# A change to a kernel

A Trainium2 kernel in raw Bass. Each change is traced through the code before it is run; then its result is given, and at the end why.

## The inputs

From the reference program:

~~~python
D_MODEL = 2048
BATCH = 1
SEQ = 256
DEPTH = 1
CTX_LEN = 256
GRID_W = 64
GLA_HEADS = 4
GLA_V_WIDTH = D_MODEL // 2
GLA_K_WIDTH = GLA_V_WIDTH // 2
GLA_HEAD_K = GLA_K_WIDTH // GLA_HEADS
GLA_HEAD_V = GLA_V_WIDTH // GLA_HEADS
GLA_GATE_RANK = 16
GLA_GATE_TEMP = 16.0
GLA_CHUNK = 64
HY_WIDTH = D_MODEL // 2
HY_EMB_DIM = 33
HY_FILTER_HIDDEN = 64
HY_N_INNER = 2
HY_FAST_DECAY = 0.3
HY_SLOW_DECAY = 1.5
HY_DECAY_TARGET = 1e-2
FFN_HIDDEN = ((8 * D_MODEL // 3 + 255) // 256) * 256
NORM_EPS = 1e-6
IN_SIZES = (GLA_K_WIDTH, GLA_K_WIDTH, GLA_V_WIDTH, GLA_GATE_RANK, GLA_GATE_RANK,
            GLA_V_WIDTH, 3 * HY_WIDTH, 2 * D_MODEL)
IN_WIDTH = sum(IN_SIZES)
IN_OFFSETS = tuple(sum(IN_SIZES[:i + 1]) for i in range(len(IN_SIZES) - 1))
CTX_COL_START = IN_SIZES[0]
CTX_COL_END = sum(IN_SIZES[:5])
kernel_name = "hybrid_gla_hyena_dit_layer"
~~~

The reference program's inputs, by name, type and shape:

~~~text
x: float32 [1, 256, 2048]
c: float32 [1, 2048]
ctx: float32 [1, 256, 2048]
c_ctx: float32 [2048]
w_ada: float32 [1, 2048, 12288]
b_ada: float32 [1, 12288]
norm_pre_mix: float32 [1, 2048]
norm_post_mix: float32 [1, 2048]
norm_pre_ffn: float32 [1, 2048]
norm_post_ffn: float32 [1, 2048]
w_in: float32 [1, 2048, 10272]
gla_wg_f: float32 [1, 16, 512]
gla_bg_f: float32 [1, 512]
gla_wg_b: float32 [1, 16, 512]
gla_bg_b: float32 [1, 512]
gla_norm: float32 [1, 256]
hy_short_w: float32 [1, 3, 3072]
hy_short_b: float32 [1, 3072]
hy_emb_w: float32 [1, 33, 64]
hy_emb_b: float32 [1, 64]
hy_mlp_w: float32 [1, 2, 64, 64]
hy_mlp_b: float32 [1, 2, 64]
hy_freq: float32 [1, 3, 64]
hy_out_w: float32 [1, 64, 2048]
hy_skip: float32 [1, 1024]
p_gla: float32 [1, 1024, 2048]
p_hy: float32 [1, 1024, 2048]
w_out: float32 [1, 2048, 2048]
ffn_gate: float32 [1, 2048, 5632]
ffn_up: float32 [1, 2048, 5632]
ffn_down: float32 [1, 5632, 2048]
~~~

## The kernel

This version passes the check below. Parts that the changes do not touch are left out, as marked.

~~~python
import math
from contextlib import ExitStack
import numpy as np
import concourse.bass as bass
from concourse import mybir
D, SEQ, CTX = 2048, 256, 256
HEADS, DK, DV, RANK = 4, 128, 256, 16
KW_, VW_ = HEADS * DK, HEADS * DV
CHUNK, TEMP = 64, 16.0
HY, EMB, HID = 1024, 33, 64
FFN = 5632
EPS = 1e-6
P = 128
KD = D // P
C_Q, C_K, C_V, C_LR = 0, KW_, 2 * KW_, 2 * KW_ + VW_
C_G = C_LR + 2 * RANK
C_ZH = C_G + VW_
C_MG = C_ZH + 3 * HY
K_ID, K_ONE, K_TRI, K_TRC, K_REL, K_FWD = 0, 128, 256, 640, 896, 1408
K_SEL = K_FWD + 1024
K_END = K_SEL + 32
def layer(nc, x, c, ctxt, c_ctx, w_ada, b_ada, n_pre_mix, n_post_mix, n_pre_ffn, n_post_ffn, w_in,
# ... lines 23 to 27 left out
    MUL, ADD, SUB = ALU.mult, ALU.add, ALU.subtract
    es = ExitStack()
    with es:
        def sem(name):
            return es.enter_context(nc.semaphore(name))
        KB = 1024
        O_RAW, O_HI, O_A2, O_ACC, O_GB = 0, 32 * KB, 48 * KB, 56 * KB, 64 * KB
        O_HX, O_RC, O_M, O_C = 72 * KB, 104 * KB, 136 * KB, 192 * KB
        O_COL = O_C + K_END * 4
# ... lines 37 to 40 left out
        es.enter_context(nc.sbuf_tensor("arena", [P, ARENA], u8))
        BASE = nc.sbuf_base - ARENA
        def at(name, off, shape, dt=f32):
            return nc.alloc_sbuf_tensor_at(name, shape, dt, offset=BASE + off)
# ... lines 45 to 51 left out
        hxc = at("hxc", O_HX, [P, 2, KD, 512], f32r)
        hx, hc = hxc[:, 0], hxc[:, 1]
        ada_raw = [at(f"ada_raw{i}", O_M + o * KB, [P, 4, 512]) for i, o in enumerate((0, 8, 48))]
        kvp = at("kvp", O_A2, [P, 12, 512])
        win = at("win", O_HX + 8 * KB, [P, 2, HY])
# ... lines 57 to 60 left out
        kk = at("kk", O_RC + 16 * KB, [P, 2, 2, HY])
        toks = at("toks", O_M + 16 * KB, [P, 4, D])
        outw = at("outw", O_RC + 24 * KB, [HID, D])
        modrow = at("modrow", O_EVC, [P, 512])
        lrq = at("lrq", O_EVC, [P, 512])
        lrw = at("lrw", O_C + K_TRI * 4, [P, KD, 32])
        hdn = at("hdn", O_C + K_TRI * 4 + 2048, [HID, 2, 256])
# ... lines 68 to 73 stand in the diff
        mlpw = at("mlpw", O_RAW + 5 * KB + 256, [HID, 2, HID])
        vrow1 = at("vrow1", O_RAW + 8 * KB, [P, P])
# ... lines 76 to 91 left out
        ssq = at("ssq", O_RC + 28 * KB, [P, HEADS, SEQ])
# ... lines 93 to 113 left out
        pa = at("pa", O_M + 38 * KB, [P, 2, SEQ])
# ... lines 115 to 126 left out
        cp = at("cp", O_C, [P, K_END])
        col1 = at("col1", O_COL, [P, P])
        col2 = at("col2", O_COL + 512, [P, 112])
        modc = at("modc", O_COL + 960, [P, 6, KD])
# ... lines 131 to 133 left out
        st = at("st", O_COL + 1472, [P, 40])
        eps = at("eps", O_COL + 1632, [P, 1])
# ... lines 136 to 145 left out
        ps = es.enter_context(nc.psum_tensor("ps", [P, 4096], f32))
        def bank(b, n=1):
            return ps[:, 512 * b:512 * (b + n)]
        def halves(b, part):
            return bank(b, 2).rearrange("p (t h n) -> p t h n", t=2, h=2)[:, :, part, :]
        kk_dram = nc.dram_tensor("kk_dram", [P, 4 * HY], f32, kind="Internal").ap()
# ... lines 152 to 158 stand in the diff
        ada_in = [sem(f"ada_in{i}") for i in range(3)]
        ada_mm, ada_rows = sem("ada_mm"), sem("ada_rows")
        ada_cols, ada_mod = sem("ada_cols"), sem("ada_mod")
# ... lines 162 to 169 stand in the diff
        hi_done, lo_done, mm_done = sem("hi_done"), sem("lo_done"), sem("mm_done")
        ev_act, ev_dve, gate_done = sem("ev_act"), sem("ev_dve"), sem("gate_done")
        x_sem = {e: sem(f"step_{e}") for e in "pda"}
        a2_in = [sem(f"a2_in{i}") for i in range(2)]
        a2_done = sem("a2_done")
        s_wgz, s_kks, s_kkl, s_inv = sem("s_wgz"), sem("s_kks"), sem("s_kkl"), sem("s_inv")
        s_row = [sem(f"s_row{i}") for i in range(4)]
        s_x1 = sem("s_x1")
        j_act, j_dve, j_pe = sem("j_act"), sem("j_dve"), sem("j_pe")
        j_cols, j_mod, j_x, w_half = sem("j_cols"), sem("j_mod"), sem("j_x"), sem("w_half")
# ... lines 180 to 188 left out
        c_act, c_dve, c_pe = sem("c_act"), sem("c_dve"), sem("c_pe")
        NKV = 24
        GROUPS = ([("q", i, 4) for i in range(2)] + [("g", i, 4) for i in range(4)]
# ... lines 192 to 194 left out
        UNITS = [(None, "kv", u % 3, u // 3, False) for u in range(NKV)]
# ... lines 196 to 201 left out
        N_GRP = {kind: [n for n, gr in enumerate(GROUPS) if gr[0] == kind] for kind, _, _ in GROUPS}
        def last_unit(n):
# ... lines 204 to 210 stand in the diff
            return 3 + u % 5 if u < NKV else u % RING
        def arrival(u):
# ... lines 213 to 215 left out
        def banks_of(n):
            kind, i, _ = GROUPS[n]
# ... lines 218 to 234 stand in the diff
        def steps_at(u):
            return [n for n, s in enumerate(STEPS) if s[2] == u]
        def upto(table, engine, n):
            return sum(engine in s[-1] for s in table[:n + 1])
        def enter_step(eng, me, table, sems, n):
            order = table[n][-1]
            k = order.index(me)
            for e in (order[:k] if k else "pda"):
                v = upto(table, e, n if k else n - 1)
# ... lines 244 to 254 stand in the diff
        START += [("sine", i, "pda") for i in range(3)]
# ... lines 256 to 269 stand in the diff
            w3 = w_in.rearrange("(k p) n -> p k n", p=P)
            if kind == "kv":
                return w3[:, 2 * q:2 * q + 2, C_K + 512 * i:C_K + 512 * (i + 1)], 2
            if kind in ("q", "g", "zh", "mg"):
                c0 = {"q": C_Q, "g": C_G, "zh": C_ZH, "mg": C_MG}[kind] + 256 * i
# ... lines 275 to 280 left out
        def _(sp):
            for v, r0, nr in ((c, 0, 16), (c_ctx, 16, 16)):
                sp.dma_start(vrow1[r0:r0 + nr, :], v.rearrange("a (r n) -> (a r) n", n=P)
# ... lines 284 to 296 stand in the diff
                    sp.wait_ge(ada_mm, n - 2)
                for c_ in range(2):
# ... lines 299 to 301 left out
            def weight_load(uu):
                if NKV <= uu < NKV + 3:
                    sp.wait_ge(a2_done, 32)
                    sp.wait_ge(ada_cols, NB)
                elif NKV + 3 <= uu < NKV + RING:
                    unit_done(sp, max(u for u in range(NKV) if slot_of(u) == uu - NKV))
                elif uu >= NKV + RING:
                    unit_done(sp, uu - RING)
                elif uu >= 5:
                    unit_done(sp, uu - 5)
                srcw, kt_n = unit_source(uu)
                dst = raw[:, slot_of(uu), :].rearrange("p (k n) -> p k n", k=kt_n)
                sp.dma_start(dst, srcw).then_inc(arrival(uu)[0], 16)
            for n in range(3):
                ada_load(n)
# ... lines 317 to 331 stand in the diff
                weight_load(uu)
            gate3 = w_gate.rearrange("(k p) n -> p k n", p=P)
            up3 = w_up.rearrange("(k p) n -> p k n", p=P)
            with sp.Fori(0, NG // 2) as it:
                for j in range(16):
                    w3 = (gate3, up3)[j // 4 % 2]
                    sp.wait_ge(mm_done, it * 16 + (NM + j - RING + 1))
# ... lines 339 to 342 left out
            with sp.Fori(0, FFN // P // 4) as it:
                for j in range(8):
                    sp.wait_ge(mm_done, it * 8 + (NM + NF + j - RING + 1))
# ... lines 346 to 349 left out
            for t in range(2):
                for hh in range(2):
                    sp.wait_ge(e_dve, 1 + 2 * t + hh)
                    sp.dma_start(out[P * t:P * (t + 1), 1024 * hh:1024 * (hh + 1)],
                                 yo[:, t, 1024 * hh:1024 * (hh + 1)]).then_inc(s_out, 16)
# ... lines 355 to 363 stand in the diff
                    pool.wait_ge(a2_done, a - 1)
                r = a % 32
                if a < 32:
                    c0, k, dst = 3 * D + 1024 * (a // 16), a % 16, a2k[:, a % 2, :]
                else:
# ... lines 369 to 379 stand in the diff
            pool.wait_ge(s_zero, 4)
# ... lines 381 to 398 stand in the diff
                a2_load(a)
# ... lines 400 to 404 left out
            pool.dma_start(grow[:], b_ada[:, 5 * D:6 * D].broadcast_to([P, D])).then_inc(s_row[2], 16)
# ... lines 406 to 410 left out
        def _(act):
            mine = [0]
            def link(ins):
                mine[0] += 1
                ins.then_inc(c_act, 1)
                act.wait_ge(c_act, mine[0])
# ... lines 417 to 426 left out
            def start_step(name, i=0):
                enter_step(act, "a", START, t_sem, startno(name, i))
                done = t_sem["a"]
                if name == "turn":
                    act.wait_ge(s_zero, 3)
                    nc.scalar.activation(cs, col1[:, 0:2 * KD].rearrange("p (a k) -> p a k", a=2),
                                         ACT.Silu).then_inc(done, 1)
# ... lines 434 to 442 stand in the diff
                    unit_done(act, uu - 4)
                nc.scalar.activation(hi[:, uu % 4, :], raw[:, slot_of(uu), :], ACT.Copy
                                     ).then_inc(hi_done, 1)
            def rows(b):
                act.wait_ge(ada_mm, 4 * b + 4)
# ... lines 448 to 490 stand in the diff
                    spectrum(4)
                if b < NB - 1:
                    rows(b + 1)
                    if b == 2:
# ... lines 495 to 501 stand in the diff
                    spectrum(7)
# ... lines 503 to 525 left out
            def step(n):
# ... lines 527 to 545 left out
                elif name == "cum":
# ... lines 547 to 549 left out
                    nc.scalar.activation(em[:].rearrange("p a b n -> p (a b) n"), r, ACT.Exp,
                                         scale=-1.0).then_inc(done, 1)
                elif name == "mix":
                    nc.scalar.activation(ot[:, 2 * i:2 * i + 2, :],
                                         bank(0).rearrange("p (e n) -> p e n", e=2), ACT.Copy)
                    nc.scalar.activation(o2[:], bank(0).rearrange("p (e n) -> p e n", e=2),
# ... lines 556 to 563 stand in the diff
            for uu in range(NKV + 3, NM):
                cut_high(uu)
# ... lines 566 to 675 left out
        def _(dve):
            mine = [0]
            V = nc.vector
            def link(ins):
                mine[0] += 1
                ins.then_inc(c_dve, 1)
                dve.wait_ge(c_dve, mine[0])
# ... lines 683 to 685 left out
            def start_step(name, i=0):
                enter_step(dve, "d", START, t_sem, startno(name, i))
                done = t_sem["d"]
                if name == "turn":
                    if i == 0:
# ... lines 691 to 697 left out
                        link(ins)
                    else:
                        V.tensor_copy(col2[:], bank(5)[:, 0:112]).then_inc(done, 1)
                elif name == "sine":
                    big = 1.5 * 2.0 ** 23
                    link(V.tensor_scalar(hdt[:, 0, :], ps[0:HID, 2048:2304],
                                         col2[0:HID, L_B + i:L_B + i + 1],
                                         col2[0:HID, L_F + i:L_F + i + 1], ADD, MUL))
                    link(V.tensor_scalar(hdt[:, 1, :], hdt[:, 0, :], 1.0 / (2.0 * math.pi), big,
                                         MUL, ADD))
                    link(V.tensor_scalar(hdt[:, 1, :], hdt[:, 1, :], -big, None, ADD))
# ... lines 709 to 716 left out
            def filter_part(m):
                i, cols = m // 4, slice(512 * (m // 2 % 2), 512 * (m // 2 % 2 + 1))
                if m == 0:
                    dve.wait_ge(s_win, 32)
                dve.wait_ge(flt_pe, m + 1)
                ins = V.tensor_tensor((filt_f, filt_b)[m % 2][:, cols], bank(7), win[:, i, cols], MUL)
                if m % 2 == 0:
                    ins.then_inc(flt_dve, 1)
                    return
                link(ins)
                if m == 1 or m == 3:
                    link(V.memset(filt_b[0:1, cols], 0.0))
                V.tensor_tensor(filt_e[:, i, cols], filt_f[:, cols], filt_b[:, cols], ADD)
                V.tensor_tensor(filt_o[:, i, cols], filt_f[:, cols], filt_b[:, cols], SUB
                                ).then_inc(flt_dve, 1)
            def a2(a):
                r = a % 32
                dve.wait_ge(a2_in[a % 2], 16 * (a // 2 + 1))
                if a < 32:
                    k, src, dst = a % 16, a2k[:, a % 2, :], acck[:]
                    if a == 16:
                        dve.wait_ge(ada_cols, 5)
                else:
# ... lines 740 to 746 stand in the diff
                        dve.wait_ge(j_cols, 1)
                if k == 0:
                    V.tensor_scalar(dst, src, cs[:, 0, 0:1], None, MUL).then_inc(a2_done, 1)
                else:
# ... lines 751 to 761 stand in the diff
                kt_ = slice(2 * b, 2 * b + 2)
                if b in (4, 7):
                    k0 = 8 * (b // 7)
                    V.tensor_tensor(modc[:, 5, k0:k0 + 8], bank(6)[:, 16:24],
                                    col1[:, B_SH2 + k0:B_SH2 + k0 + 8], ADD)
                V.tensor_tensor(modc[:, 2:4, kt_], m[:, 0], modb[:, 0, :, kt_], ADD)
# ... lines 768 to 793 stand in the diff
                        (vl, vc)[s_][:, t, 512 * (g_ - 1):512 * g_]
                V.tensor_tensor(dst, bank(idx % 4), part, ADD).then_inc(kv_ev, 1)
            def cut_low(uu):
                V.tensor_tensor(lo[:, slot_of(uu), :], raw[:, slot_of(uu), :],
                                hi[:, uu % 4, :].bitcast(f32), SUB).then_inc(lo_done, 1)
            def unit_low(uu):
                dve.wait_ge(hi_done, uu + 1)
# ... lines 801 to 836 stand in the diff
                dve.wait_ge(ev_act, n + 1)
# ... lines 838 to 841 left out
                elif kind in ("g", "mg"):
                    if kind == "g":
                        dve.wait_ge(x_sem["p"], upto(STEPS, "p", stepno("ctxs")))
                    dst = (g if kind == "g" else mg)[:, 2 * i:2 * i + 2]
                    V.tensor_tensor(dst, halves(b, 0), evc[:], ADD).then_inc(ev_dve, 1)
                elif kind == "zh":
                    link(V.tensor_tensor(evc[:], halves(b, 0), evc[:], ADD))
                    part, tile0 = i // 4, 2 * (i % 4)
                    dst = (x0[:, tile0:tile0 + 2], u_[:, tile0:tile0 + 2], zc[:])[part]
# ... lines 851 to 1107 left out
            def finish_tile(t):
# ... lines 1109 to 1116 left out
                for half in range(2):
                    cols = slice(1024 * half, 1024 * (half + 1))
# ... lines 1119 to 1132 left out
        def _(pe):
            mm, turn = nc.tensor.matmul, nc.tensor.transpose
            def start_step(name, i=0):
# ... lines 1136 to 1142 stand in the diff
                    pe.wait_ge(s_vec, 16 * 7)
                    turn(bank(5)[:, 0:112], vrow2[:], ident[0:112, 0:112]).then_inc(done, 1)
                elif name == "sine":
                    pe.wait_ge(s_emb, 48)
                    w, v = (embw[:], ztile[:]) if i == 0 else (mlpw[:, i - 1, :], hdn[:, (i - 1) % 2, :])
                    mm(ps[0:HID, 2048:2304], w, v, start=True, stop=True).then_inc(done, 1)
            def filter_part(m):
                if m == 0:
                    pe.wait_ge(s_win, 32)
                    pe.wait_ge(t_sem["a"], upto(START, "a", startno("sine", 2)))
                else:
                    pe.wait_ge(flt_dve, m)
                i, c0 = m // 4, HY * (m % 2) + 512 * (m // 2 % 2)
                mm(bank(7), hdn[:, 0, P * i:P * (i + 1)], outw[:, c0:c0 + 512], start=True, stop=True
                   ).then_inc(flt_pe, 1)
            def spectrum(m):
                if m == 0:
                    pe.wait_ge(s_fwd, 16)
                    pe.wait_ge(flt_dve, 8)
# ... lines 1162 to 1164 left out
                src = (filt_e, filt_o)[k]
# ... lines 1166 to 1169 left out
            def ada_unit(n):
                pe.wait_ge(ada_in[n % 3], 32 * (n // 3 + 1))
                if n >= 4 and n % 4 == 0:
                    pe.wait_ge(ada_mod, n // 4)
                for q in range(4):
                    ins = mm(bank(6)[32 * q:32 * q + 32, :], csp[:, 4 * (n % 4) + q, :],
                             ada_raw[n % 3][:, q, :], start=(n % 4 == 0), stop=(n % 4 == 3),
                             tile_position=(0, 32 * q))
                ins.then_inc(ada_mm, 1)
            def columns(b):
                pe.wait_ge(ada_rows, b + 1)
                for r in range(4):
                    ins = mm(bank(6)[:, 2 * r:2 * r + 2], modrow[:, P * r:P * (r + 1)], sel[:, 0:2],
                             start=True, stop=True)
                if b in (4, 7):
                    pe.wait_ge(a2_done, 16 * (1 + b // 7))
                    for j in range(8):
# ... lines 1187 to 1197 stand in the diff
            def rank_products(m):
# ... lines 1199 to 1205 stand in the diff
                             lrw[:, k, :], toks[:, :, P * k:P * (k + 1)], start=(m == 0),
                             stop=(m == 3), tile_position=(0, 32 * q))
# ... lines 1208 to 1212 left out
            def token_products(b, feat, t, k, uu, c0, first, last):
                h_, l_ = feat[:, k, P * t:P * (t + 1)], feat[:, k, 256 + P * t:256 + P * (t + 1)]
                w_h, w_l = hi[:, uu % 4, c0:c0 + 512], lo[:, slot_of(uu), c0:c0 + 512]
                mm(bank(b), h_, w_h, start=first, stop=False)
# ... lines 1217 to 1233 stand in the diff
                n, kind, i, q, _ = UNITS[uu]
                b = banks_of(n)
                if q == 0:
# ... lines 1237 to 1239 left out
                    if kind == "p" and i == 0:
                        for e in "pda":
                            if e != "p":
                                pe.wait_ge(x_sem[e], upto(STEPS, e, stepno("red")))
# ... lines 1244 to 1250 left out
                elif kind == "p":
                    feat, bb = (ohl, b) if q < 2 else (yhl, b + 2)
# ... lines 1253 to 1265 left out
            def step(n):
                name, i, _, order = STEPS[n]
# ... lines 1268 to 1274 stand in the diff
                    for q in range(4):
                        ins = mm(bank(q), ones, acc[:, 512 * q:512 * (q + 1)], start=True, stop=True)
# ... lines 1277 to 1283 left out
                elif name == "ctxw":
                    pe.wait_ge(s_tri, 16)
                    for d in range(2):
                        for t in range(2):
                            far = 1 - t if (t == 0) == (d == 0) else None
                            cols = slice(512 * d, 512 * (d + 1))
# ... lines 1290 to 1385 left out
            def head_squares():
                for e in range(2):
                    ins = mm(bank(3)[:, 0:SEQ], ones, o2[:, e, :], start=(e == 0), stop=(e == 1))
                return ins
# ... lines 1390 to 1405 stand in the diff
                    if b == NB - 1:
                        ins.then_inc(mm_done, NKV)
                for idx in range(12):
                    kv_piece(b, idx)
# ... lines 1410 to 1415 stand in the diff
                        else:
# ... lines 1417 to 1559 left out
    win = np.exp(-tt * deltas[None, :]).astype(f)
# ... lines 1561 to 1592 left out
~~~

## The check

Each version is built for the chip and then run in the instruction-level simulator with its race detector on. The run must end, and the outputs must be finite and agree with the reference within bounds. A version can fail by a data race, a semaphore race, a deadlock, NaN or inf, wrong values, a read of memory that it has not written, or a refusal by the build. The simulator fills memory that was never written with NaN and refuses most reads of bytes that still belong to an earlier tile.

## Change 1, to the kernel above

~~~diff
--- before.py
+++ after.py
@@ -68,6 +68,7 @@
         a2k = at("a2k", O_RAW, [P, 2, 1024])
         acck = at("acck", O_RAW + 8 * KB, [P, 1024])
         junk = at("junk", O_GB, [P, D])
+        junkc = at("junkc", O_HX + 16 * KB, [P, D])
         hdt = at("hdt", O_RAW, [HID, 4, 256])
         ztile = at("ztile", O_RAW + 4 * KB, [EMB, 256])
         embw = at("embw", O_RAW + 5 * KB, [EMB, HID])
@@ -152,7 +153,7 @@
         s_emb, s_fwd = sem("s_emb"), sem("s_fwd")
         s_vec = sem("s_vec")
         s_zero = sem("s_zero")
-        s_x, s_ctx = sem("s_x"), sem("s_ctx")
+        s_x, s_ctx = sem("s_x"), [sem(f"s_ctx{i}") for i in range(2)]
         s_rms, s_norm = sem("s_rms"), sem("s_norm")
         s_lrw, s_tri = sem("s_lrw"), sem("s_tri")
         s_win = sem("s_win")
@@ -162,8 +163,8 @@
         turned, evt_done, hx_done = sem("turned"), sem("evt_done"), sem("hx_done")
         flt_pe, flt_dve = sem("flt_pe"), sem("flt_dve")
         spec_pe, spec_act = sem("spec_pe"), sem("spec_act")
-        kv_pe, kv_ev = sem("kv_pe"), sem("kv_ev")
-        s_id, s_vec1 = sem("s_id"), sem("s_vec1")
+        kv_pe, kv_ev, kv_ev0 = sem("kv_pe"), sem("kv_ev"), sem("kv_ev0")
+        s_id, s_vec0, s_vec1 = sem("s_id"), sem("s_vec0"), sem("s_vec1")
         t_sem = {e: sem(f"start_{e}") for e in "pda"}
         kvw_in = [sem(f"kvw_in{i}") for i in range(5)]
         w_in_s = [sem(f"w_in{i}") for i in range(RING)]
@@ -204,7 +205,7 @@
             return NKV + sum(cnt for _, _, cnt in GROUPS[:n + 1]) - 1
         def unit_done(eng, u):
             if u < NKV:
-                eng.wait_ge(kv_pe, 4 * (u + 1))
+                eng.wait_ge(kv_pe, 4 * (u + 1) if u >= 3 else 8 + 2 * u)
             else:
                 eng.wait_ge(mm_done, u + 1)
         def slot_of(u):
@@ -218,17 +219,18 @@
             if kind in ("p", "w"):
                 return 4 * (i % 2)
             return 4 + 2 * (n % 2)
-        STEPS = [("lrsum", 0, 25, "apd"), ("decay", 1, 30, "pad"), ("ctxw", 0, 32, "pad"),
-                 ("ctxs", 0, 34, "pa"), ("decay", 0, 37, "pad"), ("kstate", 0, 39, "pad"),
-                 ("kturn", 0, 41, "pad")]
+        STEPS = [("lrsum", 0, 25, "apd"), ("decay", 1, 27, "pad"), ("ctxw", 0, 32, "pad"),
+                 ("ctxs", 0, 35, "pa"), ("decay", 0, 37, "pad"), ("kstate", 0, 42, "pad"),
+                 ("kturn", 0, 44, "pad")]
         for h in range(HEADS):
-            STEPS += [("cum", h, 43 + 8 * h, "pad"), ("score", h, 46 + 8 * h, "pd"),
-                      ("mix", h, 49 + 8 * h, "pa")]
-        STEPS += [("sumsq", 0, 76, "pda"), ("onorm", 0, 78, "d"), ("onorm", 1, 80, "d"),
-                  ("onorm", 2, 82, "d"), ("onorm", 3, 84, "d"), ("uturn", 0, 87, "pa")]
-        STEPS += [("dft", i, 93 + 5 * i, "pd") for i in range(4)]
-        STEPS += [("idft", 0, 114, "pd"), ("idft", 1, 118, "pd"), ("red", 0, 121, "pd"),
-                  ("cut", 0, 124, "d"), ("row", 0, 127, "d"), ("cut", 1, 133, "d")]
+            STEPS += [("cum", h, 46 + 8 * h, "pad"), ("score", h, 49 + 8 * h, "pd"),
+                      ("mix", h, 52 + 8 * h, "pa")]
+        STEPS += [("sumsq", 0, 79, "pda"), ("onorm", 0, 81, "d"), ("gsilu", 0, 82, "a"),
+                  ("onorm", 1, 83, "d"), ("gsilu", 1, 84, "a"), ("onorm", 2, 85, "d"),
+                  ("onorm", 3, 87, "d"), ("uturn", 0, 90, "pa")]
+        STEPS += [("dft", i, 96 + 5 * i, "pd") for i in range(4)]
+        STEPS += [("idft", 0, 117, "pd"), ("idft", 1, 121, "pd"), ("red", 0, 124, "pd"),
+                  ("cut", 0, 127, "d"), ("row", 0, 130, "d"), ("cut", 1, 136, "d")]
         PLACE = {(0, 0): 0, (0, 2): 1, (1, 1): 2, (1, 2): 3, (0, 1): 4, (1, 0): 5}
         def stepno(name, i=0):
             return next(n for n, s in enumerate(STEPS) if s[:2] == (name, i))
@@ -244,11 +246,11 @@
                 if v and (k or e != me):
                     eng.wait_ge(sems[e], v)
         A2_CHUNK = [3, 2, 4, 5]
-        A2_KV = [(5, 7), (3, 7, 11), (0, 2, 4, 6, 9, 11), (0, 2, 3, 4, 6, 11), (0, 2, 3, 4, 6, 11),
-                 (0, 2, 3, 4, 6, 11), (0, 2, 3), ()]
-        A2_AT = ([28 + int(2.4 * a) for a in range(24)] + [96 + 2 * a for a in range(8)]
-                 + [131 + 2 * a for a in range(14)] + [160 + 6 * a for a in range(5)]
-                 + [193 + 2 * a for a in range(13)])
+        A2_KV = [(), (3, 7, 9), (0, 2, 4, 6, 10), (0, 2, 3, 4, 5, 6, 10, 11), (0, 2, 3, 4, 6, 11),
+                 (0, 2, 3, 4, 6, 11), (0, 2, 3, 6), ()]
+        A2_AT = ([28 + int(2.4 * a) for a in range(19)] + [99 + 2 * a for a in range(13)]
+                 + [134 + 2 * a for a in range(13)] + [160 + 6 * a for a in range(5)]
+                 + [198 + int(1.6 * a) for a in range(14)])
         def a2_at(u):
             return [32 + a for a, v in enumerate(A2_AT) if v == u]
         START = [("turn", 0, "pda"), ("turn", 1, "pd")]
@@ -256,14 +258,25 @@
         def startno(name, i=0):
             return next(n for n, s in enumerate(START) if s[:2] == (name, i))
         NB = 8
-        AFTER = [{1: "a", 3: "at", 5: "a", 8: "a", 9: "c"}, {0: "a", 1: "at", 3: "a", 6: "a", 8: "c"}]
-        AFTER += [{0: "a", 1: "at", 2: "a", 5: "a", 7: "c"} for _ in range(NB - 3)] + [{}]
-        MOD_AT = [9, 8] + [7] * (NB - 3)
-        FILT_AFTER = [{1: 0, 4: 1, 7: 2, 10: 3}, {0: 4, 2: 5, 4: 6, 6: 7}] + [{}] * (NB - 2)
-        SPEC_AFTER = {0: 0, 1: 1, 2: 2, 3: 3, 4: 4, 6: 5, 8: 6, 10: 7}
+        AFTER = [{1: "a", 4: "x", 5: "a", 7: "at", 8: "a", 9: "c"},
+                 {0: "a", 1: "at", 3: "a", 5: "a", 7: "c", 10: "a"}]
+        AFTER += [{0: "a", 1: "t", 3: "a", 5: "a", 7: "c", 10: "a"} for _ in range(NB - 4)]
+        AFTER += [{0: "a", 1: "t", 3: "a", 5: "a", 7: "c"}, {}]
+        MOD_AT = 7
+        FILT_AFTER = [{6: 0, 8: 1, 10: 2, 11: 3}, {0: 4, 2: 5, 4: 6, 6: 7}] + [{}] * (NB - 2)
+        SPEC_AFTER = {0: 0, 1: 1, 2: 2, 3: 3, 4: 4, 6: 5, 8: 6, 9: 7}
         LR_BEFORE = {3: 0, 4: 1, 5: 2, 7: 3}
         def nth_unit(b, idx):
-            return 4 * (b + 1) + sum(AFTER[b].get(i, "").count("a") for i in range(idx))
+            return 4 * (b + 1) + (b > 1) + sum(AFTER[b].get(i, "").count("a") for i in range(idx))
+        def piece(b, idx):
+            if b:
+                return idx // 4, idx // 2 % 2, idx % 2
+            return idx // 2 % 3, idx // 6, idx % 2
+        def parts_out(eng, n):
+            if n <= 12:
+                eng.wait_ge(kv_ev0, n)
+            else:
+                eng.wait_ge(kv_ev, n - 12)
         block = es.enter_context(nc.Block())
         def unit_source(u):
             n, kind, i, q, last = UNITS[u]
@@ -284,13 +297,7 @@
                              ).then_inc(s_vec1, 16)
             for c0, c1 in ((K_ID, K_ONE + P), (K_SEL, K_END)):
                 sp.dma_start(cp[:, c0:c1], k_pack[:, c0:c1]).then_inc(s_id, 16)
-            for v, r0, nr in ((b_ada[:, 0:2 * D], 32, 32), (b_ada[:, 3 * D:5 * D], 64, 32),
-                              (n_pre_mix, 96, 16), (n_pre_ffn, 112, 16)):
-                sp.dma_start(vrow1[r0:r0 + nr, :], v.rearrange("a (r n) -> (a r) n", n=P)
-                             ).then_inc(s_vec1, 16)
-            for t0, t, landed in ((0, x, s_x), (2, ctxt, s_ctx)):
-                sp.dma_start(toks[:, t0:t0 + 2, :], t.rearrange("(t p) n -> p t n", p=P)
-                             ).then_inc(landed, 16)
+            sp.dma_start(toks[:, 0:2, :], x.rearrange("(t p) n -> p t n", p=P)).then_inc(s_x, 16)
             ada = w_ada[:, 0:2 * D].rearrange("(k p) (c n) -> p k c n", p=P, c=2)
             def ada_load(n):
                 if n >= 3:
@@ -317,15 +324,22 @@
             weight_load(0)
             ada_load(3)
             weight_load(1)
+            for t in range(2):
+                sp.dma_start(toks[:, 2 + t, :], ctxt[P * t:P * (t + 1), :]).then_inc(s_ctx[t], 16)
             weight_load(2)
             for b in range(NB - 1):
                 for n in range(3):
                     ada_load(4 * b + 4 + n)
-                for g_ in range(2):
-                    weight_load(3 * b + 3 + g_)
+                    if b == 0 and n == 1:
+                        sp.dma_start(outw[:], out_w).then_inc(s_win, 16)
+                weight_load(3 * b + 3)
+                if b == 0:
+                    sp.dma_start(win[:], k_win.rearrange("(t p) n -> p t n", p=P)
+                                 ).then_inc(s_win, 16)
                 ada_load(4 * b + 7)
+                weight_load(3 * b + 4)
                 weight_load(3 * b + 5)
-                if b == 0:
+                if b == 1:
                     sp.dma_start(lrw[:], w_in.rearrange("(k p) n -> p k n", p=P)
                                  [:, :, C_LR:C_LR + 2 * RANK]).then_inc(s_lrw, 16)
             for uu in range(NKV, NM):
@@ -355,9 +369,10 @@
             sp.wait_ge(s_out, 64)
         @block.gpsimd
         def _(pool):
-            pool.dma_start(outw[:], out_w).then_inc(s_win, 16)
-            pool.dma_start(win[:], k_win.rearrange("(t p) n -> p t n", p=P)).then_inc(s_win, 16)
-            pool.dma_start(cp[:, K_FWD:K_SEL], k_pack[:, K_FWD:K_SEL]).then_inc(s_fwd, 16)
+            for v, r0, nr in ((b_ada[:, 0:2 * D], 32, 32), (b_ada[:, 3 * D:5 * D], 64, 32),
+                              (n_pre_mix, 96, 16), (n_pre_ffn, 112, 16)):
+                pool.dma_start(vrow1[r0:r0 + nr, :], v.rearrange("a (r n) -> (a r) n", n=P)
+                               ).then_inc(s_vec0, 16)
             ada = w_ada.rearrange("(k p) n -> p k n", p=P)
             def a2_load(a):
                 if a >= 2:
@@ -369,11 +384,18 @@
                     c0, k, dst = D * A2_CHUNK[a // 32] + 1024 * (r % 2), r // 2, a2raw[:, a % 2, :]
                 pool.dma_start(dst, ada[:, k, c0:c0 + 1024]).then_inc(a2_in[a % 2], 16)
             pool.wait_ge(t_sem["a"], upto(START, "a", startno("sine", 2)))
-            for a in range(13):
+            pool.wait_ge(kv_pe, 12)
+            pool.dma_start(cp[:, K_FWD:K_SEL], k_pack[:, K_FWD:K_SEL]).then_inc(s_fwd, 16)
+            kk_half = kk[:].rearrange("p a b n -> p a (b n)")
+            for a in range(6):
+                a2_load(a)
+            pool.wait_ge(spec_act, 4)
+            pool.dma_start(kk_dram[:, 0:2 * HY], kk_half[:, 0]).then_inc(s_kks, 16)
+            for a in range(6, 9):
                 a2_load(a)
             pool.wait_ge(spec_act, 8)
-            pool.dma_start(kk_dram, kk[:].rearrange("p a b n -> p (a b n)")).then_inc(s_kks, 16)
-            for a in range(13, 32):
+            pool.dma_start(kk_dram[:, 2 * HY:4 * HY], kk_half[:, 1]).then_inc(s_kks, 16)
+            for a in range(9, 32):
                 a2_load(a)
             pool.wait_ge(kv_pe, 12 * (NB - 1) + 1)
             pool.dma_start(cp[:, K_TRI:K_FWD], k_pack[:, K_TRI:K_FWD]).then_inc(s_tri, 16)
@@ -381,18 +403,20 @@
             for dst, srcw in ((wgz[0:RANK, 0:KW_], wg_f), (wgz[RANK:2 * RANK, KW_:2 * KW_], wg_b),
                               (wgz[32:33, 0:KW_], bg_f), (wgz[32:33, KW_:2 * KW_], bg_b)):
                 pool.dma_start(dst, srcw).then_inc(s_wgz, 16)
-            pool.wait_ge(kv_ev, 12 * NB)
-            for a in range(32, 56):
+            pool.wait_ge(kv_ev, 12 * (NB - 1))
+            for a in range(32, 51):
                 a2_load(a)
             for e in "pda":
                 pool.wait_ge(x_sem[e], upto(STEPS, e, stepno("onorm", 3)))
-            pool.wait_ge(s_kks, 16)
+            pool.wait_ge(s_kks, 32)
             pool.dma_start(kk2[:].rearrange("p a b n -> p (a b n)"), kk_dram).then_inc(s_kkl, 16)
             pool.dma_start(inv[:], k_inv.rearrange("k p n -> p k n")).then_inc(s_inv, 16)
-            for a in range(56, 64):
+            for a in range(51, 59):
                 a2_load(a)
             pool.wait_ge(x_sem["d"], upto(STEPS, "d", stepno("dft", 3)))
             pool.dma_start(grow[:], b_ada[:, 2 * D:3 * D].broadcast_to([P, D])).then_inc(s_row[0], 16)
+            for a in range(59, 64):
+                a2_load(a)
             pool.wait_ge(x_sem["p"], upto(STEPS, "p", stepno("red")))
             pool.dma_start(acc[:], n_post_mix.broadcast_to([P, D])).then_inc(s_row[1], 16)
             for a in range(64, 84):
@@ -434,9 +458,22 @@
                 else:
                     nc.scalar.activation(hdn[:, i % 2, :], hdt[:, 3, :], ACT.Sin).then_inc(done, 1)
             def square(t):
-                act.wait_ge(s_ctx if t >= 2 else s_x, 16)
-                link(nc.scalar.activation(junk[:], toks[:, t, :], ACT.Square,
+                if t < 2:
+                    act.wait_ge(s_x, 16)
+                else:
+                    act.wait_ge(s_ctx[t - 2], 16)
+                link(nc.scalar.activation((junk if t < 2 else junkc)[:], toks[:, t, :], ACT.Square,
                                           accum_out=st[:, t:t + 1]))
+            def rms(s_):
+                nc.scalar.activation(st[:, 4 + 2 * s_:6 + 2 * s_], st[:, 2 * s_:2 * s_ + 2], ACT.Sqrt,
+                                     bias=eps[:, 0:1], scale=1.0 / D).then_inc(s_rms, 1)
+            def ready(func):
+                nc.scalar.activation(st[:, 39:40], eps[:, 0:1], func)
+            def kv_copy(idx):
+                g_, s_, t = piece(0, idx)
+                act.wait_ge(kv_pe, idx + 1)
+                nc.scalar.activation(kvp[:, 11 - (4 * g_ + 2 * s_ + t), :], bank(idx % 4), ACT.Copy
+                                     ).then_inc(kv_ev0, 1)
             def cut_high(uu):
                 act.wait_ge(*arrival(uu))
                 if uu >= 4:
@@ -448,43 +485,76 @@
                 if b:
                     act.wait_ge(ada_cols, b)
                 nc.scalar.activation(modrow[:], bank(6), ACT.Copy).then_inc(ada_rows, 1)
+            def affine(k, s_, dst):
+                return nc.scalar.activation(
+                    dst.rearrange("p (t n) -> p t n", t=2) if dst.ndim == 2 else dst,
+                    bank(4 + k % 2)[:, 256 * s_:256 * (s_ + 1)].rearrange("p (t n) -> p t n", t=2),
+                    ACT.Identity, bias=modc[:, 2 + s_, k:k + 1], scale=modc[:, s_, k:k + 1])
+            def first_modulate(k, s_):
+                act.wait_ge(turned, 2 * s_ + k + 1)
+                act.wait_ge(ada_mod, 1)
+                affine(k, s_, toks[:, 2 * s_:2 * s_ + 2, P * k:P * (k + 1)]).then_inc(evt_done, 1)
             def modulate(k):
-                act.wait_ge(turned, k + 1)
+                act.wait_ge(turned, k + 3)
                 act.wait_ge(ada_mod, k // 2 + 1)
+                if k == 4:
+                    act.wait_ge(flt_dve, 8)
+                if k == 8:
+                    act.wait_ge(s_kks, 32)
                 for s_ in range(2):
-                    ins = nc.scalar.activation(
-                        toks[:, 2 * s_:2 * s_ + 2, P * k:P * (k + 1)],
-                        bank(4 + k % 2)[:, 256 * s_:256 * (s_ + 1)].rearrange("p (t n) -> p t n", t=2),
-                        ACT.Identity, bias=modc[:, 2 + s_, k:k + 1], scale=modc[:, s_, k:k + 1])
+                    affine(k, s_, toks[:, 2 * s_:2 * s_ + 2, P * k:P * (k + 1)])
+                    ins = affine(k, s_, hxc[:, s_, k, 0:256])
                 ins.then_inc(evt_done, 1)
             def spectrum(m):
                 act.wait_ge(spec_pe, m + 1)
                 i, k, half = m // 4, m // 2 % 2, m % 2
                 nc.scalar.activation(kk[:, i, k, 512 * half:512 * (half + 1)], bank(7), ACT.Copy
                                      ).then_inc(spec_act, 1)
+            act.wait_ge(s_zero, 2)
+            ready(ACT.Silu)
             start_step("turn")
             square(0)
             square(1)
+            rms(0)
+            ready(ACT.Sin)
             start_step("sine", 0)
-            square(2)
-            square(3)
-            start_step("sine", 1)
-            nc.scalar.activation(st[:, 4:8], st[:, 0:4], ACT.Sqrt, bias=eps[:, 0:1],
-                                 scale=1.0 / D).then_inc(s_rms, 1)
-            start_step("sine", 2)
             cut_high(0)
             rows(0)
-            modulate(0)
-            modulate(1)
+            start_step("sine", 1)
             cut_high(1)
+            first_modulate(0, 0)
+            first_modulate(1, 0)
+            square(2)
+            kv_copy(0)
+            square(3)
             cut_high(2)
-            for b in range(NB):
+            rms(1)
+            for idx in (1, 2, 3):
+                kv_copy(idx)
+            first_modulate(0, 1)
+            first_modulate(1, 1)
+            start_step("sine", 2)
+            for idx in (4, 5):
+                kv_copy(idx)
+            cut_high(3)
+            for idx in (6, 7):
+                kv_copy(idx)
+            cut_high(4)
+            kv_copy(8)
+            rows(1)
+            kv_copy(9)
+            modulate(2)
+            modulate(3)
+            kv_copy(10)
+            cut_high(5)
+            kv_copy(11)
+            for b in range(1, NB):
                 cut_high(3 * b + 3)
                 if b == 2:
                     for m in range(3):
                         spectrum(m)
                 cut_high(3 * b + 4)
-                if b in (0, NB - 1):
+                if b == NB - 1:
                     cut_high(3 * b + 5)
                 if b == 2:
                     spectrum(3)
@@ -495,7 +565,6 @@
                         spectrum(5)
                     modulate(2 * b + 2)
                     modulate(2 * b + 3)
-                if 0 < b < NB - 1:
                     cut_high(3 * b + 5)
                 if b == 2:
                     spectrum(6)
@@ -556,8 +625,11 @@
                                          ACT.Square).then_inc(done, 1)
                 elif name == "sumsq":
                     act.wait_ge(ev_dve, N_GRP["g"][-1] + 1)
-                    nc.scalar.activation(ssq[:], ssq[:], ACT.Sqrt, bias=eps[:, 0:1], scale=1.0 / DV)
-                    nc.scalar.activation(g[:], g[:], ACT.Silu).then_inc(done, 1)
+                    nc.scalar.activation(ssq[:], ssq[:], ACT.Sqrt, bias=eps[:, 0:1], scale=1.0 / DV
+                                         ).then_inc(done, 1)
+                elif name == "gsilu":
+                    part = g[:, 4 * i:4 * i + 4]
+                    nc.scalar.activation(part, part, ACT.Silu).then_inc(done, 1)
                 elif name == "uturn":
                     nc.scalar.activation(ut[:].rearrange("p a n -> p (a n)"), bank(0, 4), ACT.Copy
                                          ).then_inc(done, 1)
@@ -740,7 +812,7 @@
                     k, src = r // 2, a2raw[:, a % 2, :]
                     dst = acc[:, 1024 * (r % 2):1024 * (r % 2 + 1)]
                     if r < 2 and a < 64:
-                        dve.wait_ge(kv_ev, 12 * NB)
+                        dve.wait_ge(kv_ev, 12 * (NB - 1))
                     elif r < 2 and a < 96:
                         dve.wait_ge(x_sem["d"], upto(STEPS, "d", stepno("row")))
                     elif r < 2:
@@ -751,11 +823,14 @@
                     dve.wait_ge(a2_done, a if a < 32 else a - 1)
                     V.scalar_tensor_tensor(dst, src, cs[:, 0, k:k + 1], dst, MUL, ADD
                                            ).then_inc(a2_done, 1)
-            def normalize(cols):
-                for t in range(4):
+            def normalize(s_, cols):
+                for t in (2 * s_, 2 * s_ + 1):
                     ins = V.tensor_scalar(toks[:, t, cols], toks[:, t, cols], st[:, 8 + t:9 + t],
                                           None, MUL)
                 ins.then_inc(s_norm, 1)
+            def inverse(s_):
+                dve.wait_ge(s_rms, s_ + 1)
+                link(V.reciprocal(st[:, 8 + 2 * s_:10 + 2 * s_], st[:, 4 + 2 * s_:6 + 2 * s_]))
             def columns(b):
                 dve.wait_ge(ada_cols, b + 1)
                 m = bank(6)[:, 0:8].rearrange("p (h k v) -> p h v k", h=2, v=2)
@@ -768,26 +843,28 @@
                 link(V.tensor_tensor(modc[:, 0:2, kt_], m[:, 1], modb[:, 1, :, kt_], ADD))
                 V.tensor_tensor(modc[:, 0:2, kt_], modc[:, 0:2, kt_], modb[:, 2, :, kt_], MUL
                                 ).then_inc(ada_mod, 1)
+            def first_features(k, s_):
+                dve.wait_ge(evt_done, 2 * s_ + k + 1)
+                src = toks[:, 2 * s_:2 * s_ + 2, P * k:P * (k + 1)]
+                high, low = (hxc[:, s_, k, c0:c0 + 256].rearrange("p (t n) -> p t n", t=2)
+                             for c0 in (0, 256))
+                link(V.tensor_copy(high, src))
+                V.tensor_tensor(low, src, high.bitcast(f32), SUB).then_inc(hx_done, 1)
             def features(k):
-                dve.wait_ge(evt_done, k + 1)
-                if k == 4:
-                    dve.wait_ge(flt_dve, 8)
-                if k == 8:
-                    dve.wait_ge(s_kks, 16)
+                dve.wait_ge(evt_done, k + 3)
                 src = toks[:, :, P * k:P * (k + 1)].rearrange("p (s t) n -> p s t n", s=2)
                 high, low = (hxc[:, :, k, c0:c0 + 256].rearrange("p s (t n) -> p s t n", t=2)
                              for c0 in (0, 256))
-                link(V.tensor_copy(high, src))
                 V.tensor_tensor(low, src, high.bitcast(f32), SUB).then_inc(hx_done, 1)
             def kv_evac(b, idx):
                 p = 12 * b + idx
-                g_, s_, t = idx // 4, idx // 2 % 2, idx % 2
+                g_, s_, t = piece(b, idx)
                 part = kvp[:, 11 - idx, :]
                 dve.wait_ge(kv_pe, p + 1)
-                if b == 0:
-                    V.tensor_copy(part, bank(idx % 4)).then_inc(kv_ev, 1)
-                    return
-                dve.wait_ge(kv_ev, p - 11)
+                if b > 1:
+                    dve.wait_ge(kv_ev, p - 23)
+                elif idx == 0:
+                    dve.wait_ge(kv_ev0, 12)
                 dst = part
                 if b == NB - 1:
                     dst = (kl, kc)[s_][:, t, :] if g_ == 0 else \
@@ -801,36 +878,51 @@
                 cut_low(uu)
             start_step("turn", 0)
             start_step("turn", 1)
-            for i in range(3):
-                start_step("sine", i)
-            dve.wait_ge(s_rms, 1)
-            link(V.reciprocal(st[:, 8:12], st[:, 4:8]))
-            normalize(slice(0, 256))
+            start_step("sine", 0)
+            inverse(0)
+            normalize(0, slice(0, 256))
+            start_step("sine", 1)
             unit_low(0)
-            normalize(slice(256, D))
             columns(0)
-            features(0)
-            features(1)
+            first_features(0, 0)
+            first_features(1, 0)
             unit_low(1)
-            for b in range(NB):
+            start_step("sine", 2)
+            unit_low(2)
+            inverse(1)
+            normalize(1, slice(0, 256))
+            normalize(0, slice(256, D))
+            first_features(0, 1)
+            first_features(1, 1)
+            normalize(1, slice(256, D))
+            unit_low(3)
+            filter_part(0)
+            filter_part(1)
+            columns(1)
+            filter_part(2)
+            features(2)
+            features(3)
+            unit_low(4)
+            filter_part(3)
+            for b in range(1, NB):
                 for idx in range(12):
                     kv_evac(b, idx)
+                    if b == 1 and idx == 0:
+                        unit_low(5)
                     if idx in FILT_AFTER[b]:
                         filter_part(FILT_AFTER[b][idx])
-                    if b == 0 and idx == 1:
-                        unit_low(2)
                     if b == NB - 1 and idx == 1:
-                        dve.wait_ge(kv_ev, 12 * b + 2)
+                        dve.wait_ge(kv_ev, 12 * (b - 1) + 2)
                         V.memset(wgz[:], 0.0).then_inc(s_zero, 1)
-                    if idx in ((3, 6, 8) if b == 0 else (1, 5, 10)):
+                    if idx in (1, 5, 10):
                         unit_low(3 * b + 3 + idx // 4)
                     if idx in A2_KV[b]:
                         a2(sum(len(x_) for x_ in A2_KV[:b]) + A2_KV[b].index(idx))
                     if b < NB - 1:
-                        if idx == MOD_AT[b]:
+                        if idx == MOD_AT:
                             columns(b + 1)
-                        if idx in (MOD_AT[b] + 1, MOD_AT[b] + 2):
-                            features(2 * b + 1 + idx - MOD_AT[b])
+                        if idx in (MOD_AT + 1, MOD_AT + 2):
+                            features(2 * b + 1 + idx - MOD_AT)
             def evac(n):
                 kind, i, cnt = GROUPS[n]
                 b = banks_of(n)
@@ -1136,7 +1228,8 @@
                 enter_step(pe, "p", START, t_sem, startno(name, i))
                 done = t_sem["p"]
                 if name == "turn" and i == 0:
-                    pe.wait_ge(s_vec1, 16 * 6)
+                    pe.wait_ge(s_vec0, 16 * 4)
+                    pe.wait_ge(s_vec1, 16 * 2)
                     pe.wait_ge(s_id, 32)
                     turn(bank(4)[:, 0:P], vrow1[:], ident).then_inc(done, 1)
                 elif name == "turn":
@@ -1187,11 +1280,13 @@
                         ins = mm(bank(6)[:, 16 + j:17 + j], acck[:, P * j:P * (j + 1)], ones[:, 0:1],
                                  start=True, stop=True)
                 ins.then_inc(ada_cols, 1)
-            def turn_tokens(k):
-                pe.wait_ge(s_norm, 1 if k < 2 else 2)
+            def turn_tokens(k, tiles=range(4)):
                 if k >= 2:
-                    pe.wait_ge(evt_done, k - 1)
-                for t in range(4):
+                    pe.wait_ge(s_norm, 4)
+                    pe.wait_ge(evt_done, k + 1)
+                else:
+                    pe.wait_ge(s_norm, 1 + tiles[0] // 2)
+                for t in tiles:
                     ins = turn(bank(4 + k % 2)[:, P * t:P * (t + 1)], toks[:, t, P * k:P * (k + 1)],
                                ident)
                 ins.then_inc(turned, 1)
@@ -1199,7 +1294,7 @@
                 if m == 0:
                     pe.wait_ge(spec_act, 8)
                     pe.wait_ge(s_lrw, 16)
-                pe.wait_ge(evt_done, 4 * m + 4)
+                pe.wait_ge(evt_done, 4 * m + 6)
                 for q in range(4):
                     k = 4 * m + q
                     ins = mm(bank(7)[32 * q:32 * q + 32, :].rearrange("p (t n) -> p t n", t=4),
@@ -1217,17 +1312,17 @@
                 mm(bank(b), h_, w_l, start=False, stop=False)
                 return mm(bank(b), l_, w_h, start=False, stop=last)
             def kv_piece(b, idx):
-                p, uu = 12 * b + idx, 3 * b + idx // 4
-                feat, t = (hx, hc)[idx // 2 % 2], idx % 2
-                if idx == 0:
-                    pe.wait_ge(hx_done, 2 * b + 1)
-                if idx % 4 == 0:
+                g_, s_, t = piece(b, idx)
+                p, uu, feat = 12 * b + idx, 3 * b + g_, (hx, hc)[s_]
+                if t == 0 and (s_ == 0 if b == 0 else idx % 4 == 0):
                     pe.wait_ge(lo_done, uu + 1)
                 if p >= 4:
-                    pe.wait_ge(kv_ev, p - 3)
+                    parts_out(pe, p - 3)
                 for kq in range(2):
-                    if idx == 0 and kq:
-                        pe.wait_ge(hx_done, 2 * b + 2)
+                    if b == 0 and idx % 6 == 0:
+                        pe.wait_ge(hx_done, idx // 3 + kq + 1)
+                    elif idx == 0:
+                        pe.wait_ge(hx_done, 2 * b + kq + 3)
                     ins = token_products(idx % 4, feat, t, 2 * b + kq, uu, 512 * kq, kq == 0, kq == 1)
                 ins.then_inc(kv_pe, 1)
             def unit(uu):
@@ -1268,7 +1363,7 @@
                 enter_step(pe, "p", STEPS, x_sem, n)
                 done = x_sem["p"]
                 if name == "lrsum":
-                    pe.wait_ge(kv_ev, 12 * NB)
+                    pe.wait_ge(kv_ev, 12 * (NB - 1))
                     ins = mm(bank(0)[0:32, :], sel, lrq[:], start=True, stop=True)
                 elif name == "red":
                     pe.wait_ge(a2_done, 64)
@@ -1390,16 +1485,15 @@
             start_step("turn", 0)
             start_step("turn", 1)
             start_step("sine", 0)
+            pe.wait_ge(t_sem["a"], 1)
+            for n in range(3):
+                ada_unit(n)
             start_step("sine", 1)
-            pe.wait_ge(t_sem["a"], 1)
-            ada_unit(0)
-            start_step("sine", 2)
-            ada_unit(1)
-            ada_unit(2)
-            turn_tokens(0)
-            turn_tokens(1)
+            turn_tokens(0, range(2))
+            turn_tokens(1, range(2))
             ada_unit(3)
             columns(0)
+            start_step("sine", 2)
             for b in range(NB):
                 if b in LR_BEFORE:
                     ins = rank_products(LR_BEFORE[b])
@@ -1410,6 +1504,9 @@
                     for what in AFTER[b].get(idx, ""):
                         if what == "a":
                             ada_unit(nth_unit(b, idx))
+                        elif what == "x":
+                            turn_tokens(0, range(2, 4))
+                            turn_tokens(1, range(2, 4))
                         elif what == "t":
                             turn_tokens(2 * b + 2)
                             turn_tokens(2 * b + 3)
~~~

### Trace

1. The hunks in order.
- `junkc` is added at `O_HX + 16 * KB`, 8 KiB.
- `s_ctx` becomes two semaphores. `kv_ev0` and `s_vec0` are added.
- `unit_done` changes for units 0 to 2. STEPS and the A2 tables are renumbered, and `gsilu` is added.
- AFTER, MOD_AT, FILT_AFTER and SPEC_AFTER change. `piece` and `parts_out` are new.
- sp: the vector loads move to pool on `s_vec0`, the context load is split, and `out_w` and `k_win` move here from pool.
- pool: `K_FWD` loads later, the `kk` store is in two halves, and the `a2_load` ranges change.
- act: `rms`, `ready`, `kv_copy`, `affine` and `first_modulate` are new. `modulate` also writes `hxc`. The prologue is reordered.
- dve: `normalize` and `inverse` work per stream, `first_features` is new, and the prologue is reordered.
- pe: `turn_tokens` takes a tile range, and the sine matmuls (bank 4) now stand among the turns (banks 4 and 5). Piece order and waits change.

2. Vector loads. `vrow1` takes four pool DMAs on `s_vec0` and two sp DMAs on `s_vec1`. The first turn waits `s_vec0` for 64 and `s_vec1` for 32, both full totals. `s_ctx[t]` counts one DMA each, and `square(2)` waits `s_ctx[0]` for 16. These close.

3. Unit release for the b = 0 order. `piece(0, idx)` gives unit 0 at idx 0, 1, 6, 7, unit 1 at 2, 3, 8, 9 and unit 2 at 4, 5, 10, 11. The last uses finish at `kv_pe` 8, 10 and 12, and `8 + 2 * u` gives 8, 10, 12. Closed.

4. Piece counts. `kv_copy` raises `kv_ev0` 12 times. Piece p = 12 waits `parts_out(9)`, which is `kv_ev0 >= 9`, and that is idx 8, the earlier user of bank 0. Piece 16 waits for 13, so `kv_ev >= 1`, the evacuation of p = 12. The accumulator slots: in b = 0, `11 - (4 * g_ + 2 * s_ + t)` maps the permuted pieces onto the slots that b = 1 reads as `11 - idx`. For b = 2, idx 0, p = 24 and the wait is `kv_ev >= 1`, which is p = 12. Closed.

5. Turn and event counts. `turned` goes 1 and 2 for stream 0, 3 and 4 for stream 1, then k + 3. `evt_done` follows the same numbering. `turn_tokens(2)` waits `evt_done >= 3`, which is `first_modulate(0, 1)`, the last reader of bank 4. `turn_tokens(3)` waits 4, the last reader of bank 5. The stream 1 turns at "x" follow piece 0, which waited `hx_done` 1 and 2, and so followed `first_modulate(0, 0)` and `(1, 0)`. Among themselves the turns are ordered.

6. Bank 4 has another user, however: `mm(ps[0:HID, 2048:2304], w, v, ...)`. Column 2048 is 512 * 4, so this is bank 4, partitions 0 to 63, columns 0 to 255. DVE reads the same range as `ps[0:HID, 2048:2304]` in its sine step. `turn_tokens(0, range(2))` writes `bank(4)[:, 0:256]`, the same bytes. Is each sine step separated from the turns?

7. Sine 1 against the first turn. PE issues `start_step("sine", 1)` and then `turn_tokens(0, range(2))`. The only wait there is `pe.wait_ge(s_norm, 1 + tiles[0] // 2)`, that is `s_norm >= 1`. DVE runs `start_step("sine", 0)`, `inverse(0)`, `normalize(0, slice(0, 256))`, which makes `s_norm` 1, and only then `start_step("sine", 1)`. So `s_norm >= 1` says nothing about DVE's sine 1 read of bank 4. In the removed DVE prologue all three sine steps came before `normalize`, and `s_norm` did carry that order. Does another wait supply it? `enter_step` for PE on sine 1 waits only on sine 0, and `turn_tokens` for k < 2 has no `t_sem` wait. Nothing orders the transpose write after the DVE read.

8. Timing of that pair. DVE's sine 1 read needs the sine 1 matmul's `t_sem["p"]`, after which PE may go straight to the turn if `s_norm` is already 1. If `s_norm` comes late, DVE issues its sine 1 right after the increment that releases PE. In both cases the two accesses start close together. The Trainium skill's page on PSUM says a TensorE write and a VectorE read of one bank and quadrant at once are a collision, and that the hardware neither arbitrates nor stalls. No order exists in any schedule.

9. Sine 2 against the turned tokens. PE goes on through `turn_tokens(1, range(2))`, `ada_unit(3)`, `columns(0)` and `start_step("sine", 2)`. "p" is first in "pda", so the wait is for sine 1 on p, d and a. ACT runs `start_step("sine", 1)` before `cut_high(1)` and `first_modulate(0, 0)`. Reaching ACT's sine 1 therefore does not mean bank 4 has been read. Further, `first_modulate` waits `ada_mod >= 1`, which DVE raises after several operations on the result of `columns(0)`, while PE can issue the sine 2 matmul directly after `columns(0)`. The sine 2 product can overwrite partitions 0 to 63 of token tiles 0 and 1 before ACT reads them. PE write and ACT read of the same bytes are unordered: a second race, and a likely source of wrong values.

10. Does a deadlock come first? PE sine 1 needs sine 0 from DVE and ACT. Both issue it without waiting for later PE work: ACT has only the squares and `rms(0)` before it. ACT's `rows(0)` needs `ada_mm` 4. It stands before ACT's sine 1, while PE reaches `ada_unit(3)` without any wait on ACT's sine 1. PE's first turns need only `s_norm` 1. `columns(0)` needs `ada_rows` 1, which `rows(0)` gives. No cycle there.

11. Further into b = 0. Piece 4 needs `lo_done` 3: DVE's `unit_low(2)` follows its sine 2 and needs ACT's `cut_high(2)`, which needs only `kv_copy(0)` and `square(3)` before it. The "x" turns need `s_norm` 2, after `rms(1)`, also free. `cut_high(4)` waits `kv_pe` 8, and pieces 5 to 7 need evacuations up to `kv_ev0` 4, already issued. `rows(1)` needs `ada_mm` 8: units after idx 1, 5, 7 and 8. The loop advances, so the races are reached.

12. Remaining places. The half stores of `kk` follow `spec_act` 4 and 8, and the reload waits `s_kks` 32; `modulate(8)` also waits 32. `gsilu` covers `g` tiles 0 to 3 and 4 to 7. What else occupies `junkc`'s bytes stands partly in left-out lines, and is not needed for the verdict. ACT's `Identity` with pointer bias and scale takes SBUF and PSUM operands as before; the new output to `hxc` is an SBUF write by ScalarE, which is allowed.

13. Weighing. The first fault met is bank 4: the first token transposes, released by `s_norm >= 1`, are not ordered after DVE's read of the sine 1 product. The sine 2 matmul is likewise not ordered after `first_modulate(0, 0)`. Both hold on every schedule as missing orders, and the race detector is on. Wrong values would be the result only without the detector. The forecast is a data race in PSUM bank 4.

Verdict before the run: it fails with a data race (chance of passing: 4 in 100).

### Result

The version failed with a data race.

~~~text
PsumBankConflict: PSUM bank conflict (core 0): DVE READ(ps) and the earlier PE WRITE(ps) both use PSUM bank 4, partitions 0-31, and nothing orders them: the earlier instruction is PE instruction #18 and engine DVE is only synchronized with PE instructions through #16.
Prior Instruction I-5167 :  PE Matmult out=[dt.float32@ps_set+2176:[[4096, 128], [1, 128]]] in=[dt.float32@cp_132_set:[[2464, 128], [1, 128]], dt.float32@toks_66_set+2048:[[8192, 128], [1, 128]]] start_tensor_calc=True stop_tensor_calc=True is_transpose=True tile_size=(128, 128) tile_position=(0, 0)  update:S[turned]++1
Current Instruction I-2696 : DVE TensorScalarPtr wait:S[start_p]>=4 out=[dt.float32@hdt_76_set:[[1024, 64], [1, 256]]] in=[dt.float32@ps_set+2048:[[4096, 64], [1, 256]], dt.float32@col2_134_set+107:[[112, 64], [1, 1]], dt.float32@col2_134_set+110:[[112, 64], [1, 1]]] op0=AluOpType.add reverse0=False op1=AluOpType.mult reverse1=False apply_transpose=False is_tensor_scalar_addr=False is_scalar_tensor_tensor=False is_tensor_tensor_scan=False negate_second_output=False  update:S[c_dve]++1
~~~

## Trying a fix

Step 7 found it: PE #18 transposes token tile 1 into `ps` column 2176, while DVE's sine 1 read, `S[start_p]>=4`, covers PE only through #16. Step 9's sine 2 write shares bank 4. Bank 7 frees both. Separately, `A2_KV[3]` leaves `columns(4)` short of `a2_done` 16.

~~~diff
--- before.py
+++ after.py
@@ -247,5 +247,5 @@
                     eng.wait_ge(sems[e], v)
         A2_CHUNK = [3, 2, 4, 5]
-        A2_KV = [(), (3, 7, 9), (0, 2, 4, 6, 10), (0, 2, 3, 4, 5, 6, 10, 11), (0, 2, 3, 4, 6, 11),
+        A2_KV = [(), (3, 7, 9), (0, 2, 4, 6, 10), (0, 1, 2, 3, 4, 5, 6, 7), (0, 2, 3, 4, 6, 11),
                  (0, 2, 3, 4, 6, 11), (0, 2, 3, 6), ()]
         A2_AT = ([28 + int(2.4 * a) for a in range(19)] + [99 + 2 * a for a in range(13)]
@@ -773,5 +773,5 @@
                 elif name == "sine":
                     big = 1.5 * 2.0 ** 23
-                    link(V.tensor_scalar(hdt[:, 0, :], ps[0:HID, 2048:2304],
+                    link(V.tensor_scalar(hdt[:, 0, :], ps[0:HID, 3584:3840],
                                          col2[0:HID, L_B + i:L_B + i + 1],
                                          col2[0:HID, L_F + i:L_F + i + 1], ADD, MUL))
@@ -1239,5 +1239,5 @@
                     pe.wait_ge(s_emb, 48)
                     w, v = (embw[:], ztile[:]) if i == 0 else (mlpw[:, i - 1, :], hdn[:, (i - 1) % 2, :])
-                    mm(ps[0:HID, 2048:2304], w, v, start=True, stop=True).then_inc(done, 1)
+                    mm(ps[0:HID, 3584:3840], w, v, start=True, stop=True).then_inc(done, 1)
             def filter_part(m):
                 if m == 0:
~~~

Bank 7's next printed user, `filter_part(0)`, waits for ACT's sine 2, hence for DVE's read. At b = 3, 3 + 5 + 6 gives `a2_done` 14 before DVE blocks in `columns(4)`, while PE needs 16. The new row gives 16 by idx 7 and still totals 32. Left-out readers of bank 4, the bytes under `junkc`, and whether `onorm` 0 reads `g` before `gsilu` 0 remain risks. Chance of passing: 66 in 100.

The patched version passed the check.

The run confirms that with the sine product in bank 7 the check reports no race, though the patched version was not run on a chip. The patch cures the fault, adds no wait and keeps the interleaved prologue. The `A2_KV` row was not tested alone, so the deadlock stays a finding from the code; the row only moves seven of the eight `a2` calls of b = 3 earlier, each by one to four pieces. The forecast's risks in left-out lines did not show.

## Why change 1 failed

The deciding rule is in the Trainium skill's PSUM page: a TensorE write and a VectorE read of one bank and quadrant need an order, because the hardware raises an error and does not stall. Before the change DVE ran all three sine steps ahead of `normalize`, so `s_norm` carried that order.

On a chip. The fault is real there as well: the transpose can also overwrite bytes that DVE still has to read.

The trace in hindsight. The forecast was right. Step 7 decided it, and the message names exactly that pair.

Steps 10 and 11 have one false phrase each. Step 10's "ACT has only the squares and `rms(0)` before it" omits `ready(ACT.Silu)`, `start_step("turn")` and `ready(ACT.Sin)`. Step 11's "needs only `kv_copy(0)` and `square(3)` before it" omits, among others, `first_modulate(0, 0)`, `first_modulate(1, 0)` and `square(2)`. Neither makes a cycle.

Step 9 says that PE's wait at sine 2 is for sine 1 "on p, d and a". The condition `if v and (k or e != me)` skips PE's own semaphore, so the wait is on d and a only. The race named in that step stands, but no run showed it by itself. The move to bank 7 removes it as well.

Step 8's "start close together" was a guess about timing, and the missing order does not need it. Step 12 left `junkc` to lines left out.

The trace looked for a cycle only up to b = 0 and did not recount the new `A2_KV` row for b = 3 against the `a2_done` wait in PE's `columns(4)`. The patched version changes that row.

To carry over. When a prologue is interleaved anew and a PSUM bank has two uses, check that some wait ahead of the later write still counts an increment that comes after the earlier use's last read. When a table of work is renumbered, recount it at every fixed wait on its total.
